# A change to a kernel

A Trainium2 kernel in raw Bass. Each change is traced through the code before it is run; then its result is given, and at the end why.

## The inputs

From the reference program:

~~~python
D_MODEL = 1024
BATCH = 1
SEQ = 1024
DEPTH = 1
GRID_W = 64
CTX_LEN = 256
N_HEADS = 8
N_KV_HEADS = 2
HEAD_DIM = 128
Q_PER_KV = N_HEADS // N_KV_HEADS
ATTN_WIDTH = N_HEADS * HEAD_DIM
KV_WIDTH = N_KV_HEADS * HEAD_DIM
WINDOW = 128
BLOCK = 128
ROPE_THETA = 10000.0
D_RNN = D_MODEL
N_LRU_BLOCKS = 16
LRU_BLOCK = D_RNN // N_LRU_BLOCKS
LRU_C = 8.0
LRU_CONV_W = 4
LRU_CONV_LEFT = 2
N_DIRS = 2
D_FF = 3 * D_MODEL
FFN_CONV_W = 3
N_MOD = 6
EPS = 1e-6
NEG_INF = -1e30
IN_SPLITS = (D_RNN, D_RNN, ATTN_WIDTH, KV_WIDTH, KV_WIDTH, D_MODEL, D_MODEL)
D_IN = sum(IN_SPLITS)
kernel_name = 'hybrid_rglru_swa_convffn_prefix_dit'
_drawn_inputs = setup_inputs
def setup_inputs(seed: int = 0) -> dict:
    key = jax.random.key(seed)
    ks = jax.random.split(key, 32)
    def nrm(k, shape, scale):
        return jax.random.normal(k, shape, jnp.float32) * scale
    u = jax.random.uniform(ks[14], (DEPTH, N_DIRS, D_RNN), jnp.float32, 0.9, 0.999)
    a0 = u ** (1.0 / LRU_C)
    return {
        'x': nrm(ks[0], (BATCH, SEQ, D_MODEL), 1.0),
        'c': nrm(ks[1], (BATCH, D_MODEL), 1.0),
        'ctx': nrm(ks[2], (BATCH, CTX_LEN, D_MODEL), 1.0),
        'c_ctx': nrm(ks[3], (D_MODEL,), 1.0),
        'w_mod': nrm(ks[4], (DEPTH, D_MODEL, N_MOD * D_MODEL), 0.5 * D_MODEL ** -0.5),
        'b_mod': nrm(ks[5], (DEPTH, N_MOD * D_MODEL), 0.02),
        'norm1_w': 1.0 + nrm(ks[6], (DEPTH, D_MODEL), 0.02),
        'w_in': nrm(ks[7], (DEPTH, D_MODEL, D_IN), D_MODEL ** -0.5),
        'lru_conv_w': nrm(ks[8], (DEPTH, LRU_CONV_W, D_RNN), LRU_CONV_W ** -0.5),
        'lru_conv_b': nrm(ks[9], (DEPTH, D_RNN), 0.02),
        'gate_a_w': nrm(ks[10], (DEPTH, N_DIRS, N_LRU_BLOCKS, LRU_BLOCK, LRU_BLOCK), LRU_BLOCK ** -0.5),
        'gate_a_b': nrm(ks[11], (DEPTH, N_DIRS, D_RNN), 0.02),
        'gate_x_w': nrm(ks[12], (DEPTH, N_DIRS, N_LRU_BLOCKS, LRU_BLOCK, LRU_BLOCK), LRU_BLOCK ** -0.5),
        'gate_x_b': nrm(ks[13], (DEPTH, N_DIRS, D_RNN), 0.02),
        'lru_lambda': jnp.log(a0) - jnp.log1p(-a0),
        'sink_logit': nrm(ks[15], (DEPTH, N_HEADS), 0.5),
        'w_o_rnn': nrm(ks[16], (DEPTH, D_RNN, D_MODEL), D_RNN ** -0.5),
        'w_o_attn': nrm(ks[17], (DEPTH, ATTN_WIDTH, D_MODEL), ATTN_WIDTH ** -0.5),
        'w_out': nrm(ks[18], (DEPTH, D_MODEL, D_MODEL), D_MODEL ** -0.5),
        'norm2_w': 1.0 + nrm(ks[19], (DEPTH, D_MODEL), 0.02),
        'w_up': nrm(ks[20], (DEPTH, D_MODEL, 2 * D_FF), D_MODEL ** -0.5),
        'ffn_conv_w': nrm(ks[21], (DEPTH, FFN_CONV_W, 2 * D_FF), FFN_CONV_W ** -0.5),
        'ffn_conv_b': nrm(ks[22], (DEPTH, 2 * D_FF), 0.02),
        'w_down': nrm(ks[23], (DEPTH, D_FF, D_MODEL), D_FF ** -0.5),
        'final_norm_w': 1.0 + nrm(ks[24], (D_MODEL,), 0.02),
    }
def setup_inputs(seed=0):
    import zlib
    import numpy as np
    out = dict(_drawn_inputs(seed))
    spreads = {}
    factors = {'ctx': 2.918,
     'norm1_w': 6.571,
     'gate_a_b': 21.744,
     'gate_x_b': 8.0,
     'sink_logit': 8.0,
     'norm2_w': 8.0,
     'ffn_conv_b': 8.0,
     'final_norm_w': 8.028}
    for name, (base, spread) in spreads.items():
        noise = np.random.default_rng([zlib.crc32(name.encode()), seed]).standard_normal(out[name].shape)
        drawn = base * np.exp(spread * noise) if base else spread * noise
        out[name] = __import__('jax').numpy.asarray(drawn.astype(out[name].dtype))
    for name, factor in factors.items():
        out[name] = (out[name] * factor).astype(out[name].dtype)
    return out
~~~

## The kernel

This version passes the check below. Parts that the changes do not touch are left out, as marked.

~~~python
import numpy as np
import concourse.bass as bass
from concourse import mybir
from contextlib import ExitStack
P = 128
D_MODEL, SEQ, CTX = 1024, 1024, 256
GRID_W, N_HEADS, HEAD_DIM, N_KV = 64, 8, 128, 2
Q_PER_KV = N_HEADS // N_KV
KV_WIDTH = N_KV * HEAD_DIM
D_FF = 3 * D_MODEL
LRU_C, N_MOD = 8.0, 6
EPS, NEG = 1e-6, -1e30
ROPE_THETA = 10000.0
KC = D_MODEL // P
# ... lines 15 to 36 left out
W_S1, W_S2, W_Q, W_S4, W_S5, W_S6 = 5, 25, 35, 43, 59, 67
A_S1, A_S2, A_Q, A_S4, A_S5 = 1, 17, 27, 35, 51
A_ST2 = 59
def rope_tables():
    half = HEAD_DIM // 2
    inv = (np.float32(ROPE_THETA) ** (-np.arange(0, half, 2, dtype=np.float32) / np.float32(half))).astype(np.float32)
    row = np.repeat(np.arange(SEQ // GRID_W), GRID_W).astype(np.float32)
    col = np.tile(np.arange(GRID_W), SEQ // GRID_W).astype(np.float32)
    cos, sin = np.zeros((P, SEQ), np.float32), np.zeros((P, SEQ), np.float32)
    for axis, pos in enumerate((row, col)):
# ... lines 47 to 54 left out
    before = np.where(k >= q, 0.0, NEG).astype(np.float32)
    after = np.where(k <= q, 0.0, NEG).astype(np.float32)
    return np.stack([before, after], 1)
def build(nc, D, out):
    f32, f32r, bf16 = mybir.dt.float32, mybir.dt.float32r, mybir.dt.bfloat16
    ALU, ACT, AX = mybir.AluOpType, mybir.ActivationFunctionType, mybir.AxisListType
    ds = bass.ds
    mult, add, sub = ALU.mult, ALU.add, ALU.subtract
    SCALE = float(HEAD_DIM) ** -0.5
    CONST = 16512
    RING = CONST + 5888
    HX = RING + 6 * 4096
    B = HX + 65536
    at = {}
    def sb(name, off, shape, dt=f32):
        at[name] = (off, off + (2 if dt == bf16 else 4) * int(np.prod(shape[1:])))
        assert at[name][1] <= 229368, name
        return nc.alloc_sbuf_tensor_at(name, shape, dt, offset=off)
# ... lines 73 to 100 left out
    wst = [sb(f"wst{s}", RING + 4096 * s, [P, KC, P]) for s in range(2)]
# ... lines 102 to 125 left out
    ks = [sb(f"ks{s}", (B + 4096, B + 24576)[s], [P, SEQ]) for s in range(N_KV)]
    kout = [sb(f"kout{s}", B + 49152 + 8192 * s, [P, ALL]) for s in range(N_KV)]
    vx = sb("vx", B + 8192, [P, XT, KV_WIDTH])
    vctx = sb("vctx", B + 65536, [P, CTX // P, KV_WIDTH])
    cosA = sb("cosA", B + 16384, [P, SEQ])
    sinA = sb("sinA", B + 20480, [P, SEQ])
    Y = sb("Y", B, [P, KC, SEQ])
    sr = [sb(f"sr{d}", B + 104448 + 5120 * d, [P, ALL]) for d in range(2)]
    si = [sb(f"si{d}", B + 45056 + 5120 * d, [P, ALL]) for d in range(2)]
    aa = [sb(f"aa{d}", B + 55296 + 5120 * d, [P, ALL]) for d in range(2)]
    qq = [sb(f"qq{d}", B + 65536 + 5120 * d, [P, ALL]) for d in range(2)]
    ghi = sb("ghi", B + 75776, [P, 4, P], f32r)
    glo = sb("glo", B + 77824, [P, 4, P], f32r)
    xc = [sb("xc0", B + 79872, [P, ALL]), sb("xc1", B + 95232, [P, ALL])]
    xch = sb("xch", B + 84992, [P, ALL], f32r)
    xcl = sb("xcl", B + 90112, [P, ALL], f32r)
    sgh = [sb(f"sgh{h}", B + 100352 + 2048 * h, [P, HALF]) for h in range(2)]
    gst = sb("gst", B + 114688, [P, 4, P])
    y_hi = sb("y_hi", B + 32768, [P, KC, SEQ], f32r)
    y_lo = sb("y_lo", B + 65536, [P, KC, SEQ], f32r)
    r_at = [B + 32768, B + 36864, B + 79872, B + 100352, B + 84992, B + 90112, B + 40960, B + 55296]
    r_hi = [sb(f"r_hi{k}", r_at[k], [P, SEQ], f32r) for k in range(KC)]
    r_lo = [sb(f"r_lo{k}", B + 4096 * k, [P, SEQ], f32r) for k in range(KC)]
# ... lines 149 to 154 stand in the diff
    yq = sb("yq", B, [P, N_HEADS, SEQ])
    khi = sb("khi", B + 32768, [P, N_KV, ALL], f32r)
    klo = sb("klo", B + 43008, [P, N_KV, ALL], f32r)
    vf = sb("vf", B + 53248, [P, TT, KV_WIDTH])
    vc_hi = sb("vc_hi", B + 63488, [P, CTX // P, KV_WIDTH], f32r)
    vc_lo = sb("vc_lo", B + 65536, [P, CTX // P, KV_WIDTH], f32r)
    vl_hi = sb("vl_hi", B + 67584, [P, 3, P], f32r)
    vl_lo = sb("vl_lo", B + 69120, [P, 3, P], f32r)
    kff = sb("kff", B + 70656, [P, N_KV, ALL])
    cosQ = sb("cosQ", B + 80896, [P, SEQ])
    sinQ = sb("sinQ", B + 84992, [P, SEQ])
    qf = [sb(f"qf{s}", (B + 101376, B + 70656)[s], [P, SEQ]) for s in range(2)]
    qs = [sb(f"qs{s}", (B + 105472, B + 74752)[s], [P, SEQ]) for s in range(2)]
    q_hi = sb("q_hi", B + 111616, [P, Q_PER_KV, P], f32r)
    q_lo = sb("q_lo", B + 113664, [P, Q_PER_KV, P], f32r)
    masks = sb("masks", B + 115712, [P, 2, P])
    NKB = 5
    prob = [sb(f"prob{s}", B + 91136 + 10240 * s, [P, Q_PER_KV, NKB * P]) for s in range(2)]
    pt_hi = sb("pt_hi", B + 70656, [P, NKB, HALF], f32r)
    pt_lo = sb("pt_lo", B + 80896, [P, NKB, HALF], f32r)
    crow = [sb("crow0", B + 16384, [P, D_MODEL]), sb("crow1", B + 32768, [P, D_MODEL])]
    csig = [sg[1], sb("csig1", B + 36864, [P, D_MODEL])]
# ... lines 177 to 190 left out
    wup = [[sb(f"wup{c}", RING + 8192 + 4096 * c, [P, KC, P]) for c in range(2)], wst]
# ... lines 192 to 218 left out
    ga_d = nc.dram_tensor("ga_scratch", [KC, P, SEQ], f32).ap()
# ... lines 220 to 222 left out
    with ctx:
        acc = [ctx.enter_context(nc.psum_tensor(f"acc{s}", [P, SEQ], f32)) for s in range(2)]
        gp = ctx.enter_context(nc.psum_tensor("gp", [P, 4 * HALF], f32))
# ... lines 226 to 229 left out
        w_hi w_ready g_loaded g_zero g_hi_s g_ready xc_centre xc_ready xc_hi xc_lo gate_full
        gate_read ix_done ex_done th_done sq2_done m_done root_done b_done scan_done y_done y_hi_s y_lo_s q_cos q_sin q_rope kv_loaded rope_loaded k_hi_s k_lo_s vc_s s_full s_max s_neg
# ... lines 232 to 234 left out
        S = {n: ctx.enter_context(nc.semaphore(n)) for n in names}
# ... lines 236 to 251 left out
        w_loaded = [ctx.enter_context(nc.semaphore(f"w_loaded{s}")) for s in range(2)]
# ... lines 253 to 257 left out
        sg_loaded = [ctx.enter_context(nc.semaphore(f"sg_loaded{s}")) for s in range(2)]
# ... lines 259 to 267 left out
        def o_bank(t):
            return (acc[0][:, :], acc[1][:, :], gp[:, 0:SEQ], gp[:, SEQ:2 * SEQ])[t % 4]
        def full(eng, a0, per=0, i=0):
            wait(eng, S["acc_full"], a0 + 1 + per * i)
        def slot_read(eng, a0, per=0, i=0):
            wait(eng, acc_read[a0 % 2], a0 // 2 + 1 + per // 2 * i)
        def later(c, n):
            return not isinstance(c, int) or c >= n
        def pairs(eng, step):
# ... lines 277 to 279 left out
            with eng.Fori(2, KC // 2) as j:
# ... lines 281 to 285 left out
        first_out = (gp[:, 0:SEQ], gp[:, SEQ:2 * SEQ], acc[1][:, :], acc[0][:, :])
# ... lines 287 to 289 left out
        def units(eng, step, finish):
# ... lines 291 to 294 left out
            with eng.Fori(2, XT - 1) as n:
# ... lines 296 to 303 left out
        def up_pairs(eng, step):
            step(1, 0)
            step(2, 0)
            with eng.Fori(1, NWP // 2 - 1) as i:
# ... lines 308 to 311 left out
        up_bank = [(acc[0], acc[0], acc[1], acc[1], gp, gp, gp)[f][:, HALF * (0, 1, 0, 1, 0, 1, 2)[f]:][:, 0:HALF] for f in range(7)]
        def plain_row(p, c):
            return (gp[:, SEQ * c:SEQ * (c + 1)] if p == 0 else acc[c][:, :])
# ... lines 315 to 319 left out
        def ffn_col(base, p):
            return pcol[:, base + p:base + p + 1] if isinstance(p, int) else pcol[:, ds(p + base, 1)]
        def conv_col(tap, c, p):
            return ffn_col(C_FCW + 2 * FC * tap + FC * c, p)
        def row_of(t, p):
            return t[p] if isinstance(p, int) else t.rearrange("k p n -> p k n")[:, ds(p, 1), :].rearrange("p o n -> p (o n)")
        def pt_bank(j):
            b = j % 3
            return acc[b // 2][:, HALF * (b % 2):HALF * (b % 2 + 1)]
        att_out = acc[1][:, HALF:SEQ]
# ... lines 330 to 335 left out
        def _(sp):
# ... lines 337 to 346 left out
            def load_w(src, n0, kc=KC, per=0, i=0):
                if per or n0 >= 2:
                    wait(sp, S["w_ready"], n0 - 1 + per * i)
                sp.dma_start(wst[n0 % 2][:, 0:kc, :], src).then_inc(w_loaded[n0 % 2], 16)
            w_in, w_or, w_oa, w_out, w_up = (D[n] for n in ("w_in", "w_o_rnn", "w_o_attn", "w_out", "w_up"))
            w_dn = D["w_down"]
            def col(w, base, i):
                if isinstance(i, int):
                    return w[base // P + i]
                return w.rearrange("b p k n -> p b k n")[:, ds(i + base // P, 1), :, :].rearrange("p o k n -> p (o k) n")
            load_w(col(w_in, COL_R, 0), 0)
            load_w(col(w_in, COL_RG, 0), 1)
            for s in range(N_KV):
                sp.dma_start(kraw[s][:, :, :], col(w_in, COL_K, s)).then_inc(kw_loaded[s], 16)
# ... lines 361 to 366 left out
            for n in range(2):
                load_w(col(w_in, COL_V, n), W_V + n)
            for n in range(2):
                load_w(col(w_in, COL_R, n), W_RC + n)
            sp.wait_ge(S["mod_sum"], 2 * KC + 6)
            sp.dma_start(cosA[:, :], D["rope_cos"]).then_inc(S["rope_loaded"], 16)
            sp.dma_start(sinA[:, :], D["rope_sin"]).then_inc(S["rope_loaded"], 16)
            def load_gates(c, waits):
                if waits is not None:
                    wait(sp, S["g_ready"], waits)
                for b in range(2):
                    for q, name in ((0, "gate_a_w"), (2, "gate_x_w")):
                        src = D[name][0].rearrange("d n k m -> k n d m")
                        if isinstance(c, int):
                            blk = src[:, 2 * c + b, :, :]
                        else:
                            blk = src[:, ds(2 * c + b, 1), :, :].rearrange("k o d m -> k (o d) m")
                        sp.dma_start(gst[64 * b:64 * b + 64, q:q + 2, 64 * b:64 * b + 64], blk).then_inc(S["g_loaded"], 16)
            sp.wait_ge(S["g_zero"], 1)
            load_gates(0, None)
            load_w(col(w_in, COL_RG, 1), W_S1 + 1)
            def chunk_step(i, e, j):
                if later(i, 2):
                    load_w(col(w_in, COL_R, i), w_chunk(e, 0), per=6, i=j)
                    load_w(col(w_in, COL_GA, i), w_chunk(e, 1), per=6, i=j)
                    load_w(col(w_in, COL_RG, i), w_chunk(e, 2), per=6, i=j)
                load_gates(i, i)
            pairs(sp, chunk_step)
            def load_sg(m, s, i):
                slot_read(sp, A_S2 + s, 2, i)
                sp.dma_start(ra[s][:, :], ga_d.rearrange("k p n -> p k n")[:, ds(m, 1), :].rearrange("p o n -> p (o n)"))\
                    .then_inc(sg_loaded[s], 16)
            for m in range(2):
                load_w(col(w_in, COL_GA, m), W_S2 + m)
            for m in range(2):
                load_w(col(w_or, 0, m), W_S2 + 2 + m)
            for h in range(2):
                sp.wait_ge(ga_stored[h], 16 * (KC - 2))
            with sp.Fori(1, KC // 2) as i:
                for s in range(2):
                    load_w(col(w_or, P * s, 2 * i), W_S2 + 2 + s, per=2, i=i)
                    load_sg(2 * i + s, s, i)
            load_w(col(w_in, COL_Q, 0), W_Q)
            load_w(col(w_in, COL_Q, 1), W_Q + 1)
            full(sp, A_S2 + 9)
            slot_read(sp, A_S2 + 8)
            sp.dma_start(cosQ[:, :], D["rope_cos"]).then_inc(S["rope_loaded"], 16)
            sp.dma_start(sinQ[:, :], D["rope_sin"]).then_inc(S["rope_loaded"], 16)
            sp.dma_start(masks[:, :, :], D["masks"]).then_inc(S["late_loaded"], 16)
            sp.wait_ge(S["ksv_stored"], 16 * 4)
            sp.dma_start(kff[:, :, :], k_d.rearrange("h p n -> p h n")).then_inc(S["kf_load"], 16)
            sp.dma_start(vf[:, :, :], v_d).then_inc(S["kv_loaded"], 16)
            with sp.Fori(1, KC // 2) as i:
                load_w(col(w_in, COL_Q, 2 * i), W_Q, per=2, i=i)
                load_w(col(w_in, COL_Q + P, 2 * i), W_Q + 1, per=2, i=i)
            def load_t1(m, s):
                sp.dma_start(t1[s][:, :], t1_d[m] if isinstance(m, int) else
                             t1_d.rearrange("k p n -> p k n")[:, ds(m, 1), :].rearrange("p o n -> p (o n)"))\
                    .then_inc(t1_loaded[s], 16)
            for s in range(2):
                load_w(col(w_in, COL_GB, s), W_S4 + 2 * s)
                load_w(col(w_oa, 0, s), W_S4 + 2 * s + 1)
                if s == 0:
                    sp.wait_ge(S["o_read"], N_KV * XT)
# ... lines 431 to 433 left out
            with sp.Fori(1, KC // 2) as i:
                for s in range(2):
                    load_w(col(w_in, COL_GB + P * s, 2 * i), W_S4 + 2 * s, per=4, i=i)
                    load_w(col(w_oa, P * s, 2 * i), W_S4 + 2 * s + 1, per=4, i=i)
# ... lines 438 to 447 left out
            def load_out(m):
                if m < KC:
                    load_w(col(w_out, 0, m), W_S5 + m)
                else:
                    load_w(col(w_up, D_FF * (m - KC), 0), W_S6 + m - KC)
# ... lines 453 to 474 left out
            for c in range(2):
                load_w(col(w_up, D_FF * c, 1), W_S6 + 2 + c)
            def load_up(e, i):
                for c in range(2):
                    sp.dma_start(wup[e % 2][c][:, :, :], col(w_up, D_FF * c + P * (e + 1), 2 * i)).then_inc(up_loaded[e % 2], 16)
# ... lines 480 to 483 left out
            sp.wait_ge(S["w_ready"], W_S6 + 4)
# ... lines 485 to 488 left out
            def load_dn(n):
# ... lines 490 to 492 left out
                sp.dma_start(wst[n % 2][:, 0:PK, :], w_dn[q, m]).then_inc(dn_loaded[n % 2], 16)
# ... lines 494 to 550 left out
        def _(pool):
            def ones_of(k):
                return ones[:, :].rearrange("p (o n) -> p o n", o=1).to_broadcast([P, k, P])
            def split_w(n0, kc=KC, last_use=None, per=0, i=0):
                s = n0 % 2
                wait(pool, w_loaded[s], 16 * (n0 // 2 + 1) + 16 * (per // 2) * i)
                if last_use is not None:
                    full(pool, last_use, per, i)
                nc.gpsimd.tensor_tensor(whi[s][:, 0:kc, :], wst[s][:, 0:kc, :], ones_of(kc), mult).then_inc(S["w_hi"], 1)
                pool.wait_ge(S["w_hi"], n0 + 1 + per * i)
                nc.gpsimd.tensor_tensor(wlo[s][:, 0:kc, :], wst[s][:, 0:kc, :], whi[s][:, 0:kc, :], sub)\
                    .then_inc(S["w_ready"], 1)
            nc.gpsimd.memset(ones[:, :], 1.0).then_inc(S["consts_set"], 1)
            nc.gpsimd.memset(epsc[:, :], EPS).then_inc(S["consts_set"], 1)
            def low_w(n):
                pool.wait_ge(S["w_hi"], n + 1)
                nc.gpsimd.tensor_tensor(wlo[n % 2][:, :, :], wst[n % 2][:, :, :], whi[n % 2][:, :, :], sub)\
                    .then_inc(S["w_ready"], 1)
            low_w(0)
            low_w(1)
            for s in range(N_KV):
                pool.wait_ge(S["kw_hi_s"], s + 1)
                nc.gpsimd.tensor_tensor(kw_lo[s][:, :, :], kraw[s][:, :, :], kw_hi[s][:, :, :], sub).then_inc(S["kw_ready"], 1)
# ... lines 574 to 577 left out
            def split_gates(c):
# ... lines 579 to 583 left out
                nc.gpsimd.tensor_tensor(glo[:, :, :], gst[:, :, :], ghi[:, :, :], sub).then_inc(S["g_ready"], 1)
# ... lines 585 to 592 left out
            split_gates(0)
            pool.wait_ge(S["rc_full"], 1)
            pool.wait_ge(S["xc_lo"], 1)
            split_w(W_S1 + 1)
            def split_after(sem, value, n0, j):
                wait(pool, S[sem], value)
                split_w(n0, per=6, i=j)
            def chunk_step(i, e, j):
                if later(i, 2):
                    split_after("acc_full", A_S1 + 2 * i, w_chunk(e, 1), j)
                    split_after("acc_full", A_S1 + 1 + 2 * i, w_chunk(e, 2), j)
                else:
                    split_w(W_S1 + 2, last_use=A_S1 + 2)
                    gated_input(0, 0, between=1)
                    return
                gated_input(i - 1, 1 - e)
                split_gates(i)
                split_after("ga_full", 2 * i - 2, w_chunk(e, 3), j)
            pairs(pool, chunk_step)
            split_w(W_S2 + 1, last_use=A_S1 + 15)
            gated_input(KC - 1, 1)
            pool.wait_ge(S["w_ready"], W_S2 + 3)
# ... lines 615 to 621 stand in the diff
            with pool.Fori(1, KC // 2) as i:
                split_w(W_Q, last_use=A_Q - 2, per=2, i=i)
                split_w(W_Q + 1, last_use=A_Q - 1, per=2, i=i)
            pool.wait_ge(S["kv_loaded"], 16)
            nc.gpsimd.tensor_scalar(vc_hi[:, :, :], vf[:, 0:2, :], 1.0, None, mult).then_inc(S["vc_s"], 1)
            pool.wait_ge(S["vc_s"], 1)
            nc.gpsimd.tensor_tensor(vc_lo[:, :, :], vf[:, 0:2, :], vc_hi[:, :, :], sub).then_inc(S["vc_s"], 1)
            def split_queries(n, kh, u):
                if not isinstance(u, int) or u > 0:
                    wait(pool, S["s_full"], 4 * u)
                cols = slice(P * n, P * n + P) if isinstance(n, int) else ds(n * P, P)
                q = yq[:, Q_PER_KV * kh:Q_PER_KV * (kh + 1), cols]
                one = ones[:, :].rearrange("p (o n) -> p o n", o=1).to_broadcast([P, Q_PER_KV, P])
                nc.gpsimd.tensor_tensor(q_hi[:, :, :], q, one, mult).then_inc(S["q_s"], 1)
                wait(pool, S["q_s"], 2 * u + 1)
                nc.gpsimd.tensor_tensor(q_lo[:, :, :], q, q_hi[:, :, :], sub).then_inc(S["q_s"], 1)
            def split_values(n, kh, u):
                if not isinstance(u, int) or u > 0:
                    wait(pool, S["o_full"], u)
                edge = isinstance(n, int) and n in (0, XT - 1)
                t, lo, nl = (2 + (0 if n == 0 else n - 1), 1, 2) if edge else (n + 1, 0, 3)
                v = vf[:, t:t + nl, P * kh:P * (kh + 1)] if isinstance(t, int) else vf[:, ds(t, nl), P * kh:P * (kh + 1)]
# ... lines 644 to 646 left out
                nc.gpsimd.tensor_tensor(vl_lo[:, lo:3, :], v, vl_hi[:, lo:3, :], sub).then_inc(S["v_s"], 1)
# ... lines 648 to 656 left out
            def part_of_merge(part):
                n0, a0 = W_S4 + part // 2, A_Q + 6 + part // 2
                s = n0 % 2
                if part % 2 == 0:
                    pool.wait_ge(w_loaded[s], 16 * (n0 // 2 + 1))
                    full(pool, a0)
                    nc.gpsimd.tensor_tensor(whi[s][:, :, :], wst[s][:, :, :], ones_of(KC), mult).then_inc(S["w_hi"], 1)
                else:
                    pool.wait_ge(S["w_hi"], n0 + 1)
                    nc.gpsimd.tensor_tensor(wlo[s][:, :, :], wst[s][:, :, :], whi[s][:, :, :], sub).then_inc(S["w_ready"], 1)
# ... lines 667 to 675 left out
            with pool.Fori(0, KC) as i:
                split_w(W_S4 + 2, last_use=A_S4, per=2, i=i)
                split_w(W_S4 + 3, last_use=A_S4 + 1, per=2, i=i)
# ... lines 679 to 685 left out
            for m in range(KC):
                if m < KC - 2:
                    split_w(W_S5 + m + 2, last_use=A_S5 + m)
                else:
                    split_w(W_S6 + m - (KC - 2), last_use=A_S5 + m)
# ... lines 691 to 693 left out
        def _(pe):
# ... lines 695 to 699 left out
            def weights(n0, per=0, i=0):
                pe.wait_ge(S["w_ready"], n0 + 1 + per * i)
            def slot_free(a0, per=0, i=0):
                slot_read(pe, a0 - 2, per, i)
            def half(a0, n0, h, x_h, x_l, kc=KC, width=HALF, paced=None):
                s = n0 % 2
                o = acc[a0 % 2][:, HALF * h:HALF * h + width]
# ... lines 707 to 714 left out
            def product(a0, n0, x_h, x_l, kc=KC, per=0, i=0, paced=None):
                weights(n0, per, i)
                slot_free(a0, per, i)
                half(a0, n0, 0, x_h, x_l, kc, paced=paced)
                half(a0, n0, 1, x_h, x_l, kc).then_inc(S["acc_full"], 1)
            pe.wait_ge(S["consts_set"], 2)
            for k in range(KC // 2):
                pe.wait_ge(S["sq_pair"], k + 1)
                for h in range(2):
                    last = mm(acc[0][:, HALF * h:HALF * (h + 1)], ones[:, :], xsq[:, 2 * k + 1, HALF * h:HALF * (h + 1)],
# ... lines 725 to 846 left out
            for j in range(2):
                gate(KC - 1, 2 * j)
                weights(W_S2 + j)
                slot_free(A_S2 + j)
                half(A_S2 + j, W_S2 + j, 0, hx_hi, hx_lo)
                gate(KC - 1, 2 * j + 1)
                half(A_S2 + j, W_S2 + j, 1, hx_hi, hx_lo).then_inc(S["acc_full"], 1)
            def branch_part(row, w_h, w_l, k, h):
                part = slice(HALF * h, HALF * (h + 1))
                return three(row[:, part], w_h[:, k, :], w_l[:, k, :], r_hi[k][:, part], r_lo[k][:, part], k == 0, k == KC - 1)
            def branch_weights(n0):
                return whi[n0 % 2], wlo[n0 % 2]
            first_rows = [gp[:, SEQ * m:SEQ * (m + 1)] for m in range(2)] + [acc[A_S2 % 2][:, :]]
            first_weights = [branch_weights(W_S2 + 2), branch_weights(W_S2 + 3), (third_hi, third_lo)]
            pe.wait_ge(S["gate_read"], 4 * KC)
            pe.wait_ge(S["ga_read"], 2 * (KC - 2))
            for m in range(3):
                weights(W_S2 + 2 + m)
                if m == 2:
                    slot_read(pe, A_S2)
                for k in range(KC - 1):
                    if m == 0:
                        pe.wait_ge(S["y_lo_s"], k + 1)
                    for h in range(2):
                        branch_part(first_rows[m], *first_weights[m], k, h)
            pe.wait_ge(S["y_lo_s"], KC)
            for m in range(3):
# ... lines 874 to 887 stand in the diff
            with pe.Fori(0, KC // 2) as i:
                product(A_Q, W_Q, hx_hi, hx_lo, per=2, i=i)
                product(A_Q + 1, W_Q + 1, hx_hi, hx_lo, per=2, i=i)
            pe.wait_ge(S["k_lo_s"], 1)
            pe.wait_ge(S["vc_s"], 2)
            def score(n, kh, u, h):
                if h == 0:
                    pe.wait_ge(S["q_s"], 2 * u + 2)
                pair = gp[:, 1024 * (h % 2):1024 * (h % 2) + 1024]
                if not (isinstance(u, int) and u == 0 and h < 2):
                    pe.wait_ge(S["s_neg"], 4 * u + h - 1)
                if is_edge(n):
                    c0, o0, w = CTX + (0 if n == 0 else P * (n - 1)), 256, 256
                else:
                    c0, o0, w = (n - 1) * P + CTX, 128, 384
                def keys(t, c, width):
                    return t[:, kh, c:c + width] if isinstance(c, int) else t[:, kh, ds(c, width)]
                mm(pair[:, o0:512], q_hi[:, h, :], keys(khi, c0, w), start=True, stop=False)
                mm(pair[:, o0:512], q_hi[:, h, :], keys(klo, c0, w), start=False, stop=False)
                mm(pair[:, o0:512], q_lo[:, h, :], keys(khi, c0, w), start=False, stop=True)
                three(pair[:, 512:768], q_hi[:, h, :], q_lo[:, h, :], keys(khi, 0, CTX), keys(klo, 0, CTX), True, True)\
                    .then_inc(S["s_full"], 1)
# ... lines 910 to 962 left out
            with pe.Fori(1, KC) as i:
# ... lines 964 to 967 left out
            for ks in (range(KC - 1), range(KC - 1, KC)):
                for h in range(2):
                    part = slice(HALF * h, HALF * (h + 1))
                    for k in ks:
                        pe.wait_ge(S["mg_lo"], k + 1)
                        last = three(acc[A_S5 % 2][:, part], whi[W_S5 % 2][:, k, :], wlo[W_S5 % 2][:, k, :],
# ... lines 974 to 976 left out
            with pe.Fori(1, KC // 2 - 1) as i:
# ... lines 978 to 986 left out
            stat = [acc[A_ST2 % 2][:, HALF * h:HALF * (h + 1)] for h in range(2)]
# ... lines 988 to 993 left out
            def plain(p, c, h):
# ... lines 995 to 997 left out
                row = plain_row(p, c)
                for k in range(KC):
# ... lines 1000 to 1002 left out
                    last = three(row[:, HALF * h:HALF * (h + 1)], whi[n0 % 2][:, k, :], wlo[n0 % 2][:, k, :],
# ... lines 1004 to 1072 left out
        def _(act):
            def act_of(o, x, f, **kw):
                return nc.scalar.activation(o, x, f, **kw)
# ... lines 1076 to 1078 left out
            def high_w(n0, sem=None, value=0):
                act.wait_ge(w_loaded[n0 % 2], 16 * (n0 // 2 + 1))
                if sem is not None:
                    act.wait_ge(S[sem], value)
                act_of(whi[n0 % 2][:, :, :], wst[n0 % 2][:, :, :], ACT.Copy).then_inc(S["w_hi"], 1)
# ... lines 1084 to 1092 left out
            for h in range(2):
                part = slice(HALF * h, HALF * (h + 1))
                ins = act_of(rstd_x[:, part], acc[0][:, part], ACT.Sqrt, scale=1.0 / D_MODEL, bias=epsc[:, 0:1])
# ... lines 1096 to 1098 left out
            for s in range(N_KV):
                act.wait_ge(kw_loaded[s], 16)
                act.wait_ge(S["silu_ready"], 2)
                act_of(kw_hi[s][:, :, :], kraw[s][:, :, :], ACT.Copy).then_inc(S["kw_hi_s"], 1)
# ... lines 1103 to 1110 left out
            def key_row(kh):
# ... lines 1112 to 1116 left out
                act_of(kf[kh][:, :], first_out[kh], ACT.Copy).then_inc(S["k_read"], 1)
# ... lines 1118 to 1129 left out
            def value_rows(j):
                act.wait_ge(S["v_full"], j + 1)
                act.wait_ge(S["mod_sum"], 2 * KC + 4)
                act_of(vx[:, 2 * j:2 * j + 2, :], v_bank(j).rearrange("p (t n) -> p t n", t=2), ACT.Copy).then_inc(S["v_read"], 1)
            for k in range(KC):
# ... lines 1135 to 1142 left out
                if k % KQ == KQ - 1:
                    act.wait_ge(S["hx_m_c"], k + 1)
                    act_of(hc_hi[:, k - KQ + 1:k + 1, :], craw[:, k - KQ + 1:k + 1, :], ACT.Copy).then_inc(S["hx_hi_c"], 1)
            value_rows(2)
            value_rows(3)
            def lcw(t, c):
                return pcol[:, C_LCW + KC * t + c:C_LCW + KC * t + c + 1] if isinstance(c, int) else \
                    pcol[:, ds(c + (C_LCW + KC * t), 1)]
            def colat(tile, base, c):
                return tile[:, base + c:base + c + 1] if isinstance(c, int) else tile[:, ds(c + base, 1)]
            act.wait_ge(S["mod_sum"], 4 * KC)
            full(act, A_S1)
            act_of(xc[0][:, CTX:], acc[1][:, :], ACT.Identity, scale=lcw(2, 0), bias=colat(pcol, C_LCB, 0)).then_inc(S["xc_centre"], 1)
            act.wait_ge(S["cx_full"], 1)
            act_of(vctx[:, :, :], gp[:, HALF:2 * HALF].rearrange("p (t n) -> p t n", t=2), ACT.Copy).then_inc(S["cx_read"], 1)
# ... lines 1158 to 1164 left out
            for kh in range(N_KV):
                ins = act_of(kout[kh][:, 0:CTX], gp[:, 2 * HALF + CTX * kh:2 * HALF + CTX * (kh + 1)], ACT.Copy)
# ... lines 1167 to 1175 left out
            def centre(c, e):
# ... lines 1177 to 1182 left out
                act_of(xc[e][:, CTX:], acc[1][:, :], ACT.Identity, scale=lcw(2, c), bias=colat(pcol, C_LCB, c))\
# ... lines 1184 to 1204 left out
            def gelu(c):
                full(act, A_S1 + 1, 2, c)
                dst = Y[:, c, :] if isinstance(c, int) else Y[:, ds(c, 1), :].rearrange("p o n -> p (o n)")
                act_of(dst, acc[0][:, :], ACT.Gelu_apprx_tanh).then_inc(acc_read[0], 1)
            act.wait_ge(S["ksv_stored"], 16 * 4)
            gelu(0)
            def merge_gate_half(i, h):
# ... lines 1212 to 1216 left out
                row = ga_d[i, :, HALF * h:HALF * (h + 1)] if isinstance(i, int) else \
                    ga_d.rearrange("k p n -> p k n")[:, ds(i, 1), HALF * h:HALF * (h + 1)].rearrange("p o n -> p (o n)")
                act.dma_start(row, sgh[h][:, :]).then_inc(ga_stored[h], 16)
# ... lines 1220 to 1233 left out
            def high(dst, src, sem, c):
                act_of(dst[:, c, :], src[:, c, :], ACT.Copy).then_inc(S[sem], 1)
            def high_row(c):
                act_of(r_hi[c][:, :], Y[:, c, :], ACT.Copy).then_inc(S["y_hi_s"], 1)
            def merge_gate(a0, m, s, before):
                full(act, a0, 2, m)
                if before is not None:
                    act.wait_ge(*before)
                act_of(sg[s][:, :], acc[1][:, :], ACT.Sigmoid).then_inc(acc_read[1], 1)
            gate_sigmoid(KC - 1, 0)
            gate_sigmoid(KC - 1, 1)
            act.wait_ge(S["y_done"], 2 * KC - 2)
            high_row(0)
            high_row(1)
            gate_sigmoid(KC - 1, 2)
            act.wait_ge(S["ix_done"], 3 * KC - 3)
            high_row(2)
            for h in range(2):
                act.wait_ge(ga_stored[h], 16 * (KC - 2))
            high_row(3)
            act.wait_ge(w_loaded[W_S2 % 2], 16 * ((W_S2 + 2) // 2 + 1))
            full(act, A_S2)
            act.wait_ge(S["w_ready"], W_S2 + 2)
            act_of(whi[W_S2 % 2][:, :, :], wst[W_S2 % 2][:, :, :], ACT.Copy).then_inc(S["w_hi"], 1)
            gate_sigmoid(KC - 1, 3)
            decays(KC - 1)
            act.wait_ge(w_loaded[W_S2 % 2], 16 * ((W_S2 + 4) // 2 + 1))
            act.wait_ge(S["ix_done"], 3 * KC)
            act.wait_ge(S["w_ready"], W_S2 + 4)
            act_of(third_hi[:, :, :], wst[W_S2 % 2][:, :, :], ACT.Copy).then_inc(S["w_hi"], 1)
            roots(KC - 1)
            act.wait_ge(S["m_done"], 2 * KC)
            for m in range(2):
# ... lines 1267 to 1272 stand in the diff
                slot_read(act, a0, per, i)
                act.dma_start(t1_d[m] if isinstance(m, int) else
                              t1_d.rearrange("k p n -> p k n")[:, ds(m, 1), :].rearrange("p o n -> p (o n)"),
                              rt[s][:, :]).then_inc(t1_stored[s], 16)
            with act.Fori(0, KC // 2) as i:
                for s in range(2):
                    store_t1(2 * i + s, s, A_S2 + 2 + s, 2, i)
            def query_pair(i):
                for s in range(2):
                    full(act, A_Q + s, 2, i)
                    if not (isinstance(i, int) and i == 0):
                        act.wait_ge(S["q_rope"], 2 * i + s - 1)
                    elif s == 1:
                        act.wait_ge(S["k_lo_s"], 1)
                    e = (A_Q + s) % 2
                    if isinstance(i, int) and s == 0:
                        slot_read(act, A_S2 + 9)
                    act_of(qf[s][:, :], acc[e][:, :], ACT.Copy).then_inc(acc_read[e], 1)
                    slot_read(act, A_Q + s, 2, i)
                    for q in range(4):
                        act.dma_start(qs[s][32 * q:32 * q + 32, :], qf[s][32 * (q ^ 1):32 * (q ^ 1) + 32, :])\
                            .then_inc(k_swap[s], 16)
# ... lines 1295 to 1297 left out
            act_of(khi[:, :, :], kff[:, :, :], ACT.Copy).then_inc(S["k_hi_s"], 1)
            query_pair(0)
            with act.Fori(1, KC // 2) as i:
                query_pair(i)
            def exp_head(n, kh, u, h):
                act.wait_ge(S["s_neg"], 4 * u + h + 1)
                row = prob[kh][:, h, P if is_edge(n) else 0:]
                act_of(row, row, ACT.Exp, scale=-1.0, bias=negm[:, kh, h:h + 1], accum_out=rsum[:, kh, h:h + 1])\
                    .then_inc(S["s_exp"], 1)
            def high_block(n, kh, u, j):
# ... lines 1308 to 1315 left out
                act_of(pt_hi[:, kb, :], pt_bank(j), ACT.Copy).then_inc(S["pt_hi_s"], 1)
# ... lines 1317 to 1324 left out
            def out_block(n, kh, u):
                act.wait_ge(S["o_full"], u + 1)
                cols = slice(P * n, P * n + P) if isinstance(n, int) else ds(n * P, P)
                act_of(yq[:, Q_PER_KV * kh:Q_PER_KV * (kh + 1), cols],
                       att_out.rearrange("p (h n) -> p h n", h=Q_PER_KV), ACT.Copy)\
# ... lines 1330 to 1368 left out
            with act.Fori(1, KC // 2) as i:
# ... lines 1370 to 1391 left out
            for h in range(2):
# ... lines 1393 to 1397 left out
                act_of(rstd[:, part], acc[A_ST2 % 2][:, part], ACT.Sqrt, scale=1.0 / D_MODEL, bias=epsc[:, 0:1])\
# ... lines 1399 to 1404 left out
            def block_high(blk, src, sums):
                act.wait_ge(S["t_sum"], AT["t_sum"] + sums)
                act_of(blk[0][:, :, :], src, ACT.Copy).then_inc(S["t_hi"], 1)
            def plain_high(c):
                n0 = W_S6 + 2 + c
                act.wait_ge(w_loaded[n0 % 2], 16 * (n0 // 2 + 1))
                act.wait_ge(S["plain_full"], AT["plain_full"] + c + 1)
                act_of(whi[n0 % 2][:, :, :], wst[n0 % 2][:, :, :], ACT.Copy).then_inc(S["w_hi"], 1)
# ... lines 1413 to 1424 left out
            def fac_high(e, i, f):
# ... lines 1426 to 1434 left out
                act_of(fac_hi[f][:, :, :], fac_source(e, f), ACT.Copy).then_inc(S["fac_hi_s"], 1)
# ... lines 1436 to 1444 left out
            act_of(ug[:, :], plain_row(1, 0), ACT.Copy).then_inc(S["row_copied"], 1)
            act.wait_ge(S["plain_full"], AT["plain_full"] + 4)
            act_of(uv[:, :], plain_row(1, 1), ACT.Copy).then_inc(S["row_copied"], 1)
# ... lines 1448 to 1465 left out
            def first_copy(e, i):
# ... lines 1467 to 1470 left out
                act_of(p1[:, :], up_bank[0], ACT.Copy).then_inc(S["p1_done"], 1)
            def g_high(j):
                q, k = divmod(j, PK)
                act.wait_ge(g_loaded_k[k], G_AT + 16 * (q + 1))
                act_of(g_hi[q % 2][k][:, :], g_in[q % 2][k][:, :], ACT.Copy).then_inc(S["f_hi_s"], 1)
            def dn_high(n):
# ... lines 1477 to 1483 left out
                act_of(dn_hi[n % 4][:, :, :], wst[n % 2][:, 0:PK, :], ACT.Copy).then_inc(S["dn_hi_s"], 1)
# ... lines 1485 to 1528 left out
        def _(dve):
# ... lines 1530 to 1535 left out
            def colat(tile, base, c):
                return tile[:, base + c:base + c + 1] if isinstance(c, int) else tile[:, ds(c + base, 1)]
            def chunk(tile, c, c0=0, c1=None):
                c1 = tile.shape[-1] if c1 is None else c1
                return tile[:, c, c0:c1] if isinstance(c, int) else tile[:, ds(c, 1), c0:c1].rearrange("p o n -> p (o n)")
# ... lines 1541 to 1583 left out
            def low_x(k):
                dve.wait_ge(S["hx_hi_x"], k + 1)
                v.scalar_tensor_tensor(out=hx_lo[:, k, :], in0=xraw[:, k, :], scalar=mod[:, 0, 0, k:k + 1], in1=hx_hi[:, k, :],
                                       op0=add, op1=sub).then_inc(S["hx_lo_x"], 1)
# ... lines 1588 to 1613 left out
            for n in range(W_V, W_RC):
                dve.wait_ge(S["w_hi"], n + 1)
                v.tensor_tensor(wlo[n % 2][:, :, :], wst[n % 2][:, :, :], whi[n % 2][:, :, :], sub).then_inc(S["w_ready"], 1)
# ... lines 1617 to 1623 left out
            def low_context(half):
                part = slice(KQ * half, KQ * (half + 1))
                dve.wait_ge(S["hx_hi_c"], half + 1)
                v.tensor_tensor(hc_lo[:, part, :], craw[:, part, :], hc_hi[:, part, :], sub).then_inc(S["hx_lo_c"], 1)
# ... lines 1628 to 1659 left out
            def convolve(c, e, at):
                dve.wait_ge(S["xc_centre"], c + 1)
                taps(lambda a, b: xc[e][:, CTX + a:CTX + b], acc[1][:, :], SEQ,
                     lambda j: colat(pcol, C_LCW + KC * j, c), acc_read[1], in_order(at))
            def split_conv(c, e):
# ... lines 1665 to 1670 left out
                v.tensor_tensor(xcl[:, :], xc[e][:, :], xch[:, :], sub).then_inc(S["xc_lo"], 1)
# ... lines 1672 to 1677 left out
            def recur(c):
                for d in range(2):
# ... lines 1680 to 1684 left out
                    v.tensor_tensor_scan(aa[d][:, whole], aa[d][:, whole], qq[d][:, whole], 0.0, mult, add)\
                        .then_inc(S["scan_done"], 1)
                dve.wait_ge(S["scan_done"], 2 * c + 2)
# ... lines 1688 to 1705 left out
            def low_row(c):
                dve.wait_ge(S["y_hi_s"], c + 1)
                v.tensor_tensor(r_lo[c][:, :], Y[:, c, :], r_hi[c][:, :], sub).then_inc(S["y_lo_s"], 1)
# ... lines 1709 to 1711 left out
            dve.wait_ge(S["w_hi"], W_S2 + 3)
            v.tensor_tensor(wlo[W_S2 % 2][:, :, :], wst[W_S2 % 2][:, :, :], whi[W_S2 % 2][:, :, :], sub).then_inc(S["w_ready"], 1)
# ... lines 1714 to 1721 left out
            def low(dst, src, hi, hi_sem, lo_sem, c):
                dve.wait_ge(S[hi_sem], c + 1)
                v.tensor_tensor(dst[:, c, :], src[:, c, :], hi[:, c, :], sub).then_inc(S[lo_sem], 1)
            def gated_branch(m, s, i=0):
                if later(m, 2):
                    dve.wait_ge(sg_loaded[s], 16 * i)
                    dve.wait_ge(t1_stored[s], 16 * i)
                else:
                    slot_read(dve, A_S2 + s)
                full(dve, A_S2 + 2 + s, 2, i)
                e = (A_S2 + s) % 2
                row = acc[e][:, :] if later(m, 2) else gp[:, SEQ * m:SEQ * (m + 1)]
                v.tensor_tensor(rt[s][:, :], row, ra[s][:, :], mult).then_inc(acc_read[e], 1)
            for s in range(2):
                gated_branch(s, s)
            with dve.Fori(1, KC // 2) as i:
# ... lines 1738 to 1753 left out
            v.tensor_tensor(klo[:, :, :], kff[:, :, :], khi[:, :, :], sub).then_inc(S["k_lo_s"], 1)
# ... lines 1755 to 1761 left out
            with dve.Fori(1, KC // 2 - 1) as i:
# ... lines 1763 to 1803 left out
            def low_block(n, kh, u, j):
# ... lines 1805 to 1808 left out
                v.tensor_tensor(pt_lo[:, kb, :], pt_bank(j), pt_hi[:, kb, :], sub)\
# ... lines 1810 to 1827 left out
            def merge(m, s, i=0):
                slot_read(dve, A_S4 + 2 * s, 4, i)
                full(dve, A_S4 + 2 * s + 1, 4, i)
                v.tensor_tensor(sg[s][:, :], acc[0][:, :], sg[s][:, :], mult).then_inc(acc_read[0], 1)
# ... lines 1832 to 1834 left out
            def add_rest(j, row, src, e, count):
# ... lines 1836 to 1838 left out
                v.scalar_tensor_tensor(out=src, in0=src, scalar=1.0, in1=row, op0=mult, op1=mult,
# ... lines 1840 to 1846 left out
            def rest_bias(a0, a1):
                bias = pcol[:, C_BMOD + 2 * KC:C_BMOD + 6 * KC].rearrange("p (a k) -> p a k", a=4)
                v.tensor_tensor(rest[:, a0:a1, :], rest[:, a0:a1, :], bias[:, a0:a1, :], add).then_inc(S["rest_ready"], 1)
# ... lines 1850 to 1865 left out
            with dve.Fori(1, KC // 2 - 1) as i:
# ... lines 1867 to 1875 left out
            for m in range(KC):
# ... lines 1877 to 1888 left out
                for h in range(2 if last else 1):
# ... lines 1890 to 1894 left out
                    v.scalar_tensor_tensor(out=yq[:, m, part], in0=acc[slot][:, part], scalar=rest[:, 0, m:m + 1],
                                           in1=xres[m % 2][:, part], op0=mult, op1=add)\
                        .then_inc(S["x1_part"] if last and h == 0 else acc_read[slot], 1)
            link(v.tensor_tensor(sh_diff[:, :], rest[:, 1, KQ:], rest[:, 1, 0:KQ], sub))
# ... lines 1899 to 1902 left out
            def normed_low(h, k):
# ... lines 1904 to 1906 left out
                v.scalar_tensor_tensor(out=x_l[:, k % KQ, :], in0=yq[:, k, part], scalar=rest[:, 1, k:k + 1],
                                       in1=x_h[:, k % KQ, :], op0=add, op1=sub).then_inc(S["n2_lo"], 1)
# ... lines 1909 to 1927 left out
            for k in range(KQ):
                v.tensor_tensor(t1f[:, k, :], yq[:, k, HALF:SEQ], yq[:, k, 0:HALF], sub).then_inc(S["t_sum"], 1)
            def plain_low(c):
                n0 = W_S6 + 2 + c
                dve.wait_ge(S["w_hi"], n0 + 1)
                v.tensor_tensor(wlo[n0 % 2][:, :, :], wst[n0 % 2][:, :, :], whi[n0 % 2][:, :, :], sub).then_inc(S["w_ready"], 1)
            plain_low(0)
            for k in range(KQ):
                dve.wait_ge(S["t_sum"], AT["t_sum"] + k + 1)
                v.scalar_tensor_tensor(out=t2f[:, k, :], in0=yq[:, k + KQ, HALF:SEQ], scalar=rest[:, 1, k + KQ:k + KQ + 1],
                                       in1=t1f[:, k, :], op0=add, op1=sub).then_inc(S["t_sum"], 1)
            plain_low(1)
            for k in range(KQ):
                dve.wait_ge(S["t_sum"], AT["t_sum"] + KQ + k + 1)
                v.scalar_tensor_tensor(out=yq[:, k + KQ, 0:HALF], in0=yq[:, k + KQ, 0:HALF],
                                       scalar=rest[:, 1, k + KQ:k + KQ + 1], in1=t2f[:, k, :], op0=add, op1=sub)\
                    .then_inc(S["t_sum"], 1)
            def block_low(blk, src, count):
                dve.wait_ge(S["t_hi"], AT["t_hi"] + count)
                v.tensor_tensor(blk[1][:, :, :], src, blk[0][:, :, :], sub).then_inc(S["t_lo"], 1)
            for k in range(KQ):
                v.scalar_tensor_tensor(out=t3f[:, k, :], in0=yq[:, k + KQ, HALF:SEQ], scalar=sh_diff[:, k:k + 1],
                                       in1=yq[:, k, HALF:SEQ], op0=add, op1=sub).then_inc(S["t_sum"], 1)
# ... lines 1951 to 1962 left out
            def weight_sums(e, i):
# ... lines 1964 to 1970 left out
                v.tensor_tensor(wsum[2][:, :, :], g0, v0, sub).then_inc(S["wsum_done"], 1)
                dve.wait_ge(S["wsum_done"], AT["wsum_done"] + 4 * w - 3)
                v.tensor_tensor(wsum[1][:, :, :], wsum[0][:, :, :], g0, sub).then_inc(S["wsum_done"], 1)
                dve.wait_ge(S["wsum_done"], AT["wsum_done"] + 4 * w - 1)
                v.tensor_tensor(wsum[3][:, :, :], g1, wsum[1][:, :, :], sub).then_inc(S["wsum_done"], 1)
            def fac_low(e, i, f):
                w = 2 * i + e
                dve.wait_ge(S["fac_hi_s"], AT["fac_hi_s"] + 7 * w - 7 + f + 1)
                v.tensor_tensor(fac_lo[f][:, :, :], fac_source(e, f), fac_hi[f][:, :, :], sub).then_inc(S["fac_ready"], 1)
# ... lines 1980 to 2003 left out
            def bottom_right(e, i):
# ... lines 2005 to 2007 left out
                v.tensor_tensor(uu[:, :, :], acc[1][:, :].rearrange("p (a n) -> p a n", a=2),
# ... lines 2009 to 2025 left out
            def g_low(j):
                q, k = divmod(j, PK)
                dve.wait_ge(S["f_hi_s"], AT["f_hi_s"] + j + 1)
                v.tensor_tensor(g_lo[q % 2][k][:, :], g_in[q % 2][k][:, :], g_hi[q % 2][k][:, :], sub).then_inc(S["f_lo_s"], 1)
            def dn_low(n):
                dve.wait_ge(S["dn_hi_s"], AT["dn_hi_s"] + n + 1)
                v.tensor_tensor(dn_lo[n % 4][:, :, :], wst[n % 2][:, 0:PK, :], dn_hi[n % 4][:, :, :], sub).then_inc(S["dn_ready"], 1)
# ... lines 2033 to 2136 left out
~~~

## The check

Each version is built for the chip and then run in the instruction-level simulator with its race detector on. The run must end, and the outputs must be finite and agree with the reference within bounds. A version can fail by a data race, a semaphore race, a deadlock, NaN or inf, wrong values, a read of memory that it has not written, or a refusal by the build. The simulator fills memory that was never written with NaN and refuses most reads of bytes that still belong to an earlier tile.

## Change 1, to the kernel above

~~~diff
--- before.py
+++ after.py
@@ -149,6 +149,8 @@
     ra = [sb(f"ra{s}", B + 104448 + 4096 * s, [P, SEQ]) for s in range(2)]
     third_hi = sb("third_hi", B + 95232, [P, KC, P], f32r)
     third_lo = sb("third_lo", B + 75776, [P, KC, P], f32r)
+    fourth_hi = sb("fourth_hi", B + 65536, [P, KC, P], f32r)
+    fourth_lo = sb("fourth_lo", B + 69632, [P, KC, P], f32r)
     rt = [sb(f"rt{s}", B + 45056 + 4096 * s, [P, SEQ]) for s in range(2)]
     sg = [sb(f"sg{s}", B + 98304 + 4096 * s, [P, SEQ]) for s in range(2)]
     t1 = [sb(f"t1_{s}", B + 106496 + 4096 * s, [P, SEQ]) for s in range(2)]
@@ -615,7 +617,8 @@
             split_w(W_S2 + 3, last_use=A_S2 + 1)
             pool.wait_ge(S["w_hi"], W_S2 + 5)
             nc.gpsimd.tensor_tensor(third_lo[:, :, :], wst[W_S2 % 2][:, :, :], third_hi[:, :, :], sub).then_inc(S["w_ready"], 1)
-            split_w(W_S2 + 5, last_use=A_S2 + 3)
+            pool.wait_ge(S["w_hi"], W_S2 + 6)
+            nc.gpsimd.tensor_tensor(fourth_lo[:, :, :], wst[(W_S2 + 5) % 2][:, :, :], fourth_hi[:, :, :], sub).then_inc(S["w_ready"], 1)
             with pool.Fori(2, KC // 2 + 1) as i:
                 split_w(W_S2 + 2, last_use=A_S2, per=2, i=i)
                 split_w(W_S2 + 3, last_use=A_S2 + 1, per=2, i=i)
@@ -874,14 +877,14 @@
                 for h in range(2):
                     last = branch_part(first_rows[m], *first_weights[m], KC - 1, h)
                 last.then_inc(S["acc_full"], 1)
-            def branch(a0, n0, i):
+            def branch(a0, n0, i, tiles=None):
                 weights(n0, 2, i)
                 slot_free(a0, 2, i)
                 for h in range(2):
                     for k in range(KC):
-                        last = branch_part(acc[a0 % 2], *branch_weights(n0), k, h)
+                        last = branch_part(acc[a0 % 2], *(tiles or branch_weights(n0)), k, h)
                 last.then_inc(S["acc_full"], 1)
-            branch(A_S2 + 3, W_S2 + 3, 1)
+            branch(A_S2 + 3, W_S2 + 3, 1, (fourth_hi, fourth_lo))
             with pe.Fori(2, KC // 2) as i:
                 branch(A_S2 + 2, W_S2 + 2, i)
                 branch(A_S2 + 3, W_S2 + 3, i)
@@ -1267,6 +1270,9 @@
                 full(act, A_S2 + m)
                 e = (A_S2 + m) % 2
                 act_of(ra[m][:, :], acc[e][:, :], ACT.Sigmoid).then_inc(acc_read[e], 1)
+            act.wait_ge(w_loaded[(W_S2 + 5) % 2], 16 * ((W_S2 + 5) // 2 + 1))
+            act.wait_ge(S["scan_done"], 2 * KC)
+            act_of(fourth_hi[:, :, :], wst[(W_S2 + 5) % 2][:, :, :], ACT.Copy).then_inc(S["w_hi"], 1)
             act.wait_ge(S["y_done"], 2 * KC)
             high_row(KC - 1)
             def store_t1(m, s, a0, per=0, i=0):
~~~

### Trace

1. The diff, hunk by hunk.
 - Hunk 1 adds `fourth_hi` at B+65536..69632 and `fourth_lo` at B+69632..73728, both f32r `[P, KC, P]` in SBUF.
 - Hunk 2 (Pool) replaces `split_w(W_S2 + 5, last_use=A_S2 + 3)` by a wait on `w_hi` and a write of `fourth_lo` from `wst[0]`, incrementing `w_ready`.
 - Hunk 3 (PE) gives `branch` a `tiles` argument; the `A_S2 + 3`, i=1 call now reads `fourth_hi`/`fourth_lo`.
 - Hunk 4 (ACT) adds, before `high_row(KC - 1)`, waits on `w_loaded[0]` and `scan_done`, then a copy of `wst[0]` into `fourth_hi` that increments `w_hi`.

2. Hunk 1: whose bytes are these? `qq0` is B+65536..70656 and `qq1` B+70656..75776, so both new tiles lie on `qq`. `third_lo` starts at 75776 and the `r_hi` places 55296..59392 and 79872 onward stay clear. Later tenants are `vc_lo` (65536), `vl_hi` (67584), `vl_lo` (69120) and `kff` (70656).
 The scans are the printed readers of `qq`, two per chunk, and the new copy waits for `scan_done` at 2*8 = 16, the last scan. Lines 1688 to 1705, after the scans, are left out; nothing printed there reads `qq`.
 Later writers: `kff` is loaded only after `full(sp, A_S2 + 9)`, past the branch that reads the fourth tiles. `vf`, and with it `vc_lo`, comes after the same wait on SP. No overlap fault is visible.

3. Hunk 2: do the counts still run in order? W_S2 = 25.
 - n=27: ACT writes `whi[1]`, `w_hi` to 28; DVE waits 28 and raises `w_ready` to 28.
 - n=28: Pool waits `w_ready` 28, then `split_w(28)`, giving 29 and 29.
 - n=29: ACT waits `w_ready` 29, writes `third_hi`, `w_hi` 30; Pool waits 30, writes `third_lo`, `w_ready` 30.
 - n=30: the new ACT copy makes `w_hi` 31; Pool waits W_S2+6 = 31, writes `fourth_lo`, `w_ready` 31.
 Could the new copy push `w_hi` early? It follows the third copy on ACT, and that one waited for `w_ready` 29, so the order holds. The operands are ordinary SBUF operands with the same shapes and dtypes as the third tiles, legal for ACT and Pool.

4. Hunk 3: `branch(28 as W_S2+3, i=1)` calls `weights(28, 2, 1)`, which waits `w_ready` >= 28+1+2 = 31. That is raised by the `fourth_lo` write, itself after `fourth_hi`. The accumulator target is `acc[(A_S2+3)%2]` = `acc[0]`, unchanged. The data path is closed by that wait.
 The next Pool use, `split_w(W_S2 + 2)` with i=2, is n=31 into `whi[1]`, with `last_use` unchanged. Its `w_hi` wait is 27+1+4 = 32, which continues from 31.

5. Hunk 4: when can the new ACT wait be met? `w_loaded[(30) % 2]` = `w_loaded[0]` must reach 16*(15+1) = 256. Loads into slot 0 are n = 0, 2, ..., so n=0 through 28 give 15 loads, 240. The value 256 therefore needs the load of n=30.
 Who issues it? SP, in `with sp.Fori(1, KC // 2) as i: for s in range(2)`. First trip, i=1:
 - s=0: `load_w` with n = 27+2 = 29, waiting for `w_ready` 28. Then `load_sg(2, 0, 1)`.
 - s=1: `load_w` with n = 28+2 = 30. Then `load_sg(3, 1, 1)`.
 So n=30 is issued only after the wait inside `load_sg(2, 0, 1)` is met, since SP meets its waits in program order.

6. What does `load_sg(2, 0, 1)` wait for? `slot_read(sp, A_S2 + s, 2, i)` with A_S2 = 17: `acc_read[1]` >= 17//2+1 + 1*1 = 10. The ninth read of that parity is A_S2 itself, the Sigmoid into `ra[0]` on ACT. The tenth is accumulator 19, A_S2+2, read by `gated_branch(0, 0)` on DVE: `v.tensor_tensor(rt[s]..., row, ra[s]...).then_inc(acc_read[e], 1)` with e = 17 % 2 = 1. This guards `ra[0]`, which the load overwrites.

7. What does `gated_branch(0, 0)` need? `full(dve, A_S2 + 2 + s, 2, i)` with i=0: `acc_full` >= 20. A_S2 and A_S2+1 give 18 and 19. The twentieth is row m=0 of the first branch rows on PE, whose closing part comes after `pe.wait_ge(S["y_lo_s"], KC)`, that is 8.
 `low_row(c)` on DVE waits for `y_hi_s` >= c+1, so the eighth `y_lo_s` needs `y_hi_s` = 8. The printed source of the last row is `high_row(KC - 1)` on ACT, `act_of(r_hi[7], Y[7]).then_inc(S["y_hi_s"], 1)`.

8. Where does `high_row(KC - 1)` stand? After the three inserted ACT lines. The wait on `w_loaded[0]` >= 256 precedes it in the same stream. The Trainium skill's page on PSUM says that ScalarE's queue is strict FIFO, so the row copy cannot pass the held `fourth_hi` copy.
 The circle: ACT waits for load n=30; SP holds that load behind `acc_read[1]` >= 10; DVE raises it only after `acc_full` 20; PE raises that only after `y_lo_s` 8; DVE needs `y_hi_s` 8; ACT would raise it only past its wait.

9. Can another increment break the circle? `load_w(..., W_S2+2+s)` before the loop covers n=27 and 28 only. Other `w_loaded[0]` loads, such as `W_Q` = 35 and later, follow the loop on SP. A tenth `acc_read[1]` from another reader would need a later accumulator of that parity to be full, and `acc_full` stands at 19 until row m=0 closes. Rows 4 to 6 of `y_hi_s` are not printed, but row 7 is needed in any case for y_hi_s to reach 8.
 In the earlier form the n=30 load was awaited by Pool inside `split_w(30)`, and neither row 7 nor the first rows stood behind that wait. The old order had no circle.

10. Weighing. The overlay on `qq` is the only other risk, and `scan_done` at 16 covers its printed readers. The circle of step 8 depends on no timing: every schedule arrives with SP at `load_sg(2, 0, 1)` and ACT at `w_loaded[0]` >= 256, neither able to move. The forecast is a deadlock before any output is formed.

Verdict before the run: it deadlocks (chance of passing: 2 in 100).

### Result

The version deadlocked.

~~~text
DeadlockException: Deadlock detected!
simulate(): machine quiescent with 42 timeline(s) still parked — deadlock:
  core 0 I-1216: parked on SemWait { wait: SyncWait { sync_type: semaphore, id: 144, ant_name: Some("w_hi"), wait_mode: sem_ge_imm, wait_value: Some(31), wait_reg: None }, receive_overhead_ns: 35 }
  core 0 I-3488: parked on SemWait { wait: SyncWait { sync_type: semaphore, id: 166, ant_name: Some("y_lo_s"), wait_mode: sem_ge_imm, wait_value: Some(8), wait_reg: None }, receive_overhead_ns: 29 }
~~~

## Trying a fix

Steps 5 to 8 found this circle. I-1216's `w_hi` 31 is the Pool wait for `fourth_hi`; I-3488's `y_lo_s` 8 is the PE wait closing the first rows. The last `high_row` must precede the `w_loaded` wait, so only the inserted ACT lines move.

~~~diff
--- before.py
+++ after.py
@@ -1271,9 +1271,9 @@
                 e = (A_S2 + m) % 2
                 act_of(ra[m][:, :], acc[e][:, :], ACT.Sigmoid).then_inc(acc_read[e], 1)
+            act.wait_ge(S["y_done"], 2 * KC)
+            high_row(KC - 1)
             act.wait_ge(w_loaded[(W_S2 + 5) % 2], 16 * ((W_S2 + 5) // 2 + 1))
             act.wait_ge(S["scan_done"], 2 * KC)
             act_of(fourth_hi[:, :, :], wst[(W_S2 + 5) % 2][:, :, :], ACT.Copy).then_inc(S["w_hi"], 1)
-            act.wait_ge(S["y_done"], 2 * KC)
-            high_row(KC - 1)
             def store_t1(m, s, a0, per=0, i=0):
                 slot_read(act, a0, per, i)
~~~

Row 7 now leads to `y_lo_s` 8, `acc_full` 20, `acc_read[1]` 10 and the load of n=30, none of which needs `fourth_hi`. The `store_t1` loop behind the copy is first needed by `gated_branch` with i=1, so no new circle appears. Counts and tile places are unchanged: `w_hi` still goes from 30 to 31 on ACT. The remaining risk is a left-out user of the bytes from B+65536 to B+73728. Chance of passing: 90 in 100.

The patched version passed the check.

The run confirms that the reordered ACT lines remove the deadlock; the patched version was not run on a chip. It cures the fault, with the tiles and counts kept. As SP stands, no usable overlap is given up. "must precede the `w_loaded` wait" is too strong: issuing block 30 on SP before `load_sg(2, 0, 1)` would also cut the circle. `scan_done` was not tested alone.

## Why change 1 failed

A wait may precede work on an in-order engine only if what it awaits needs none of that work; the kernel's `wait_ge` lines give this rule. Before the change, Pool awaited block 30 in `split_w`, and the last `high_row` was free of it. A chip would hang too: these are semaphore waits on in-order streams, and the Trainium skill's page on debugging hangs lists unsatisfiable waits as a cause.

The trace in hindsight. The forecast was right. Steps 5 to 8 decided it, and the counts 256, 10, 20 and 8 hold. Step 9 has two false details. The slot 0 loads n=32 and n=34 stand in later trips of the same SP loop, not after it; they still come after the load of n=30. Also, `W_Q` = 35 is odd, so that load goes to `w_loaded[1]`, and the first query load of slot 0 is `W_Q + 1` = 36. It too follows the loop on SP, so the conclusion stands. Step 2's list of later tenants is incomplete: `qf[1]` and `pt_hi` at B+70656 and the declared `y_lo` at B+65536 also cover these bytes. Steps 2 and 9 leave lines 1688 to 1705 and rows 4 to 6 unread; the deadlock does not depend on them. The failing run does not test step 2's overlay doubt; the patched version keeps the same tiles and passes in the simulator, but there the copy also follows the wait for `y_done` at 16.

To carry over. When a wait on a prefetched load is moved ahead of work on an in-order engine, follow the loader's own program order back to that load, and check that no wait before it depends on the work now held behind the new wait.
